# A change to a kernel

A Trainium2 kernel in Tile for eight cores. Each change is traced through the code before it is run; then its result is given, and at the end why.

## The inputs

From the reference program:

~~~python
D_MODEL = 2048
BATCH = 1
SEQ = 512
DEPTH = 1
HEAD_DIM = 128
ROPE_THETA = 10000.0
BLOCK = 128
A_PATTERNS = ((128, 1), (512, 4), (2048, 16))
A_HEADS_PER_GROUP = 4
A_GROUPS = len(A_PATTERNS)
A_HEADS = A_HEADS_PER_GROUP * A_GROUPS
A_QKV = A_HEADS * HEAD_DIM
A_OUT = A_HEADS_PER_GROUP * HEAD_DIM
B_Q_HEADS = 8
B_KV_HEADS = 2
B_GROUP = B_Q_HEADS // B_KV_HEADS
B_WINDOW = 128
B_Q = B_Q_HEADS * HEAD_DIM
B_KV = B_KV_HEADS * HEAD_DIM
IN_COLS = 3 * A_QKV + B_Q + 2 * B_KV + 2 * D_MODEL
PEER_HEADS = 8
PEER_QDIM = 256
PEER_HALF = PEER_QDIM // 2
N_KEYS = 128
N_EXPERTS = N_KEYS * N_KEYS
PEER_TOPK = 16
PEER_CHUNK = 128
PLE_DIM = 256
LN_EPS = 1e-5
DN_ALPHA = (2 * DEPTH) ** 0.25
DN_BETA = (8 * DEPTH) ** -0.25
kernel_name = "hybrid_dilated_swa_peer_deepnorm"
_drawn_inputs = setup_float32
def setup_float32(seed: int = 0) -> dict:
    key = jax.random.key(0)
    ks = jax.random.split(key, 18)
    f = jnp.float32
    def nrm(k, shape, scale):
        return jax.random.normal(k, shape, f) * scale
    return {
        "x": nrm(ks[0], (BATCH, SEQ, D_MODEL), 1.0),
        "p": nrm(ks[1], (DEPTH, BATCH, SEQ, PLE_DIM), 1.0),
        "w_in": nrm(ks[2], (DEPTH, D_MODEL, IN_COLS), D_MODEL ** -0.5),
        "sinks": nrm(ks[3], (DEPTH, B_Q_HEADS), 0.5),
        "w_branch_a": nrm(ks[4], (DEPTH, A_OUT, D_MODEL), A_OUT ** -0.5),
        "w_branch_b": nrm(ks[5], (DEPTH, B_Q, D_MODEL), B_Q ** -0.5),
        "w_out": nrm(ks[6], (DEPTH, D_MODEL, D_MODEL), DN_BETA * D_MODEL ** -0.5),
        "ln1_g": 1.0 + nrm(ks[7], (DEPTH, D_MODEL), 0.02),
        "ln1_b": nrm(ks[8], (DEPTH, D_MODEL), 0.02),
        "peer_wq": nrm(ks[9], (DEPTH, D_MODEL, PEER_HEADS * PEER_QDIM), D_MODEL ** -0.5),
        "peer_subkeys": nrm(ks[10], (DEPTH, PEER_HEADS, 2, N_KEYS, PEER_HALF), PEER_HALF ** -0.5),
        "peer_u": nrm(ks[11], (DEPTH, N_EXPERTS, D_MODEL), D_MODEL ** -0.5),
        "peer_v": nrm(ks[12], (DEPTH, N_EXPERTS, D_MODEL), DN_BETA * PEER_HEADS ** -0.5),
        "ple_gate": nrm(ks[13], (DEPTH, D_MODEL, D_MODEL), D_MODEL ** -0.5),
        "ple_proj": nrm(ks[14], (DEPTH, PLE_DIM, D_MODEL), DN_BETA * PLE_DIM ** -0.5),
        "ln2_g": 1.0 + nrm(ks[15], (DEPTH, D_MODEL), 0.02),
        "ln2_b": nrm(ks[16], (DEPTH, D_MODEL), 0.02),
    }
def setup_float32(seed=0):
    import zlib
    import numpy as np
    out = dict(_drawn_inputs(seed))
    spreads = {}
    factors = {'sinks': 8.0, 'ln2_g': 2.748, 'ln2_b': 2.901}
    for name, (base, spread) in spreads.items():
        noise = np.random.default_rng([zlib.crc32(name.encode()), seed]).standard_normal(out[name].shape)
        drawn = base * np.exp(spread * noise) if base else spread * noise
        out[name] = __import__('jax').numpy.asarray(drawn.astype(out[name].dtype))
    for name, factor in factors.items():
        out[name] = (out[name] * factor).astype(out[name].dtype)
    return out
def setup_inputs():
    return {k: jnp.asarray(v).astype(jnp.bfloat16) for k, v in setup_float32(0).items()}
~~~

## The kernel

This version passes the check below. Parts that the changes do not touch are left out, as marked.

~~~python
import numpy as np
import concourse.bass as bass
import concourse.tile as tile
from concourse import mybir
from concourse.kernels.custom_comms import mesh
BF = mybir.dt.bfloat16
F32 = mybir.dt.float32
U32 = mybir.dt.uint32
ALU = mybir.AluOpType
ACTF = mybir.ActivationFunctionType
AX = mybir.AxisListType
RG = [list(range(8))]
ALPHA = float(2.0 ** 0.25)
SCALE = float(128.0 ** -0.5)
NEG = -1e30
ALL = ("core_a", "core_b", "hbm")
def input_shard_spec():
    return {
        "sinks": (None, ALL),
        "w_branch_a": (None, None, ALL),
        "w_branch_b": (None, None, ALL),
        "w_out": (None, ALL, None),
# ... lines 23 to 29 left out
def _tables():
# ... lines 31 to 39 left out
    ma = np.zeros((2, 128, 1408), np.float32)
    for p in range(2):
        def g0(rel):
            d = (2 * i + p)[:, None] - (128 * rel + 2 * (blk % 64) + np.where(blk < 64, p, 1 - p))[None, :]
            return (d >= 0) & (d <= 128)
# ... lines 45 to 48 left out
        ma[p] = np.where(np.concatenate(ok, 1), 0.0, NEG)
    dq = off[:, None] - off[None, :]
    mb = np.where(np.concatenate([(dq + 128 >= 0) & (dq + 128 <= 127), (dq >= 0)], 1), 0.0, NEG)
# ... lines 52 to 54 left out
    iota = np.tile(np.arange(128, dtype=np.float32)[None, :], (128, 1))
    return rope, ma, mb.astype(np.float32), np.concatenate([ident, swap, ones, iota], 1)
def kernel(tc, ins, outs):
# ... lines 58 to 62 left out
    rope_d = nc.inline_tensor(rope_np.astype(bf), name="rope_tab")
    ma_d = nc.inline_tensor(ma_np.astype(bf), name="mask_a")
    mb_d = nc.inline_tensor(mb_np.astype(bf), name="mask_b")
    c_d = nc.inline_tensor(c_np.astype(bf), name="consts")
    pid = nc.partition_id()
    par = pid % 2
    slot = pid // 2
    kvh = pid // 4
    x_d = ins["x"][0]
    w_d = ins["w_in"][0]
    with ExitStack() as es:
        cst = es.enter_context(tc.tile_pool(name="cst", bufs=1))
        blk = es.enter_context(tc.tile_pool(name="blk", bufs=19))
        b8 = es.enter_context(tc.tile_pool(name="b8", bufs=6))
        wk = es.enter_context(tc.tile_pool(name="wk", bufs=2))
        ps = es.enter_context(tc.tile_pool(name="ps", bufs=2, space=bass.MemoryType.PSUM))
        flip = [0]
        def evac(out, in_, scale=None, act=False):
            flip[0] += 1
            if act or flip[0] % 2:
                if scale is None:
                    nc.scalar.copy(out, in_)
                else:
                    nc.scalar.mul(out, in_, scale)
            else:
                if scale is None:
                    nc.vector.tensor_copy(out, in_)
                else:
                    nc.vector.tensor_scalar(out, in_, scale, None, ALU.mult)
        def mm():
            return ps.tile([128, 512], F32, name="mm", tag="mm", bufs=4)
        def aux():
            return ps.tile([128, 512], F32, name="aux", tag="aux", bufs=2)
        def auxt():
            return ps.tile([128, 8, 128], BF, name="auxt", tag="aux", bufs=2)
        def utr():
            return ps.tile([128, 8, 128], BF, name="utr", tag="utr", bufs=2)
        def b4(shape, dt, name):
            return blk.tile(shape, dt, name=name, tag="blk")
        def t8(shape, dt, name):
            return b8.tile(shape, dt, name=name, tag="b8")
        def sm2(shape, dt, name):
            return wk.tile(shape, dt, name=name, tag="t2", bufs=6)
        def a2a(out, in_):
            mesh.tile_mesh_alltoall_device(tc, out, in_, replica_groups=RG)
        def ag(out, in_):
            mesh.tile_mesh_allgather_device(tc, out, in_, "R p f -> S p R f", replica_groups=RG)
        with tc.manual_schedule(engines={mybir.EngineType.PE}):
            clock = [0.0]
            later = []
            def after(delay, cost, fn):
                later.append((clock[0] + delay, len(later), cost, fn))
            def due(limit):
                while True:
                    ready = [e for e in later if e is not None and e[0] <= limit]
                    if not ready:
                        return
                    e = min(ready, key=lambda z: (z[0], z[1]))
                    later[e[1]] = None
                    clock[0] = max(clock[0], e[0]) + e[2]
                    e[3]()
            def pe(cost, fn, arrive=0.0):
                due(max(clock[0], arrive))
                clock[0] = max(clock[0], arrive)
                fn()
                clock[0] += cost
            fillers = []
            def hold(dst, src):
                nc.vector.tensor_copy(dst, src)
            def fill():
                while any(e is not None for e in later):
                    nxt = min(e[0] for e in later if e is not None)
                    if nxt <= clock[0] or not fillers:
                        due(max(nxt, clock[0]))
                    else:
                        cost, fn = fillers.pop(0)
                        fn()
                        clock[0] += cost
            cc = cst.tile([128, 512], BF, name="cc")
# ... lines 142 to 144 left out
            for tb in range(4):
                t = b4([128, 2048], BF, "xr")
                nc.sync.dma_start(out=t[:], in_=x_d[tb * 128:(tb + 1) * 128, :])
                xr.append(t)
            wqd = []
            v = w_d[:, bass.ds(pid * 512, 512)].rearrange("(k p) c -> p k c", p=128)
            for h in range(4):
                t = b4([128, 4, 512], BF, "wqd")
                nc.sync.dma_start(out=t[:], in_=v[:, h * 4:(h + 1) * 4, :])
                wqd.append(t)
            def load_mat(col):
                t = b4([128, 16, 128], BF, "wm")
                nc.sync.dma_start(out=t[:], in_=w_d[:, bass.ds(col, 128)].rearrange("(k p) c -> p k c", p=128))
                return t
            w_sn = load_mat(4096 + pid * 128 + kvh * 1024)
            w_qB = load_mat(4608 + pid * 128)
            def load_pair(dram, src=None):
                res = []
                v = dram.rearrange("(k p) c -> p k c", p=128)
                for h in range(2):
                    t = b4([128, 8, 256], BF, "wpair")
                    if src is not None:
                        hold(t[0:1, 0, 0:1], src)
                    nc.sync.dma_start(out=t[:], in_=v[:, h * 8:(h + 1) * 8, :])
                    res.append(t)
                return lambda k, c: res[k // 8][:, k % 8, c * 128:(c + 1) * 128]
            gw = [load_pair(w_d[:, bass.ds(6144 + n * 2048 + pid * 256, 256)]) for n in range(2)]
            xT = [t8([128, 8, 512], BF, "xT") for _ in range(2)]
            def x_block(tb):
                for h in range(2):
                    t = utr()
                    for k in range(8):
                        nc.tensor.transpose(t[:, k, :], xr[tb][:, (h * 8 + k) * 128:(h * 8 + k + 1) * 128], ident)
                    ov = xT[h][:].rearrange("p k (a m) -> p k a m", a=2)[:, :, :, tb * 64:(tb + 1) * 64]
                    evac(ov, t[:].rearrange("p k (m a) -> p k a m", a=2))
            for tb in range(4):
                pe(1.1, lambda tb=tb: x_block(tb), 4.5 + 1.7 * tb)
            rp = b4([128, 2, 1024], BF, "rp")
            hold(rp[0:1, :, 0:1024:256], xT[0][0:1, 0:2, 192:196])
            nc.scalar.dma_start(out=rp[:, :, 0:512], in_=rope_d[:, :, :].rearrange("a p t -> p a t"))
            nc.scalar.dma_start(out=rp[:, :, 512:768], in_=rope_d[:, :, bass.ds(par * 256, 256)].rearrange("a p t -> p a t"))
            nc.scalar.dma_start(out=rp[:, :, 768:1024], in_=rope_d[:, :, bass.ds(256 - par * 256, 256)].rearrange("a p t -> p a t"))
            mb = cst.tile([128, 256], BF, name="mb")
            nc.scalar.dma_start(out=mb[:], in_=mb_d[:, :])
            snk_b = cst.tile([128, 1], BF, name="snk_b")
            nc.scalar.dma_start(out=snk_b[:], in_=ins["sinks"][0:1, :].to_broadcast([128, 1]))
            ma = b4([128, 1408], BF, "ma")
            hold(ma[0:1, 0:1], xT[0][0:1, 0, 192:193])
            nc.scalar.dma_start(out=ma[:], in_=ma_d[bass.ds(par, 1), :, :].rearrange("a p t -> p (a t)"))
            snk = cst.tile([128, 2], F32, name="snk")
            nc.vector.tensor_scalar(snk[:, 0:1], snk_b[:], 1.0 / SCALE, None, ALU.mult)
            nc.vector.tensor_copy(snk[:, 1:2], snk_b[:])
            xm = cst.tile([128, 16, 64], BF, name="xm")
            for h in range(2):
                nc.vector.tensor_copy(xm[:, h * 8:(h + 1) * 8, :], xT[h][:, :, bass.ds(pid * 64, 64)])
            iot = cst.tile([128, 128, 8], BF, name="iot")
            nc.vector.tensor_copy(iot[:], iota.unsqueeze(2).to_broadcast([128, 128, 8]))
            iota8 = iot[:]
            def xall(k):
                return xT[k // 8][:, k % 8, :]
            uts, urs = [], []
            def u_fetch(src=None):
                if len(urs) < 16:
                    ec = len(urs)
                    ur = wk.tile([128, 2048], BF, name="ur", tag="ur", bufs=3)
                    if src is not None:
                        hold(ur[0:1, 0:1], src)
                    nc.sync.dma_start(out=ur[:], in_=ins["peer_u"][0][ec * 128:(ec + 1) * 128, :])
                    urs.append(ur)
            def u_load(act=False):
                ec = len(uts)
                ut = b4([128, 16, 128], BF, "ut")
                uts.append(ut)
                for h in range(2):
                    t = utr()
                    for k in range(8):
                        nc.tensor.transpose(t[:, k, :], urs[ec][:, (h * 8 + k) * 128:(h * 8 + k + 1) * 128], ident)
                    evac(ut[:, h * 8:(h + 1) * 8, :], t[:], act=act)
                u_fetch()
            wo, wbr = [], []
            lnr = cst.tile([64, 128], BF, name="lnr")
            def late_loads(src):
# ... lines 227 to 240 left out
                for _ in range(3):
                    u_fetch(src)
            zs = t8([128, 8, 512], BF, "zs")
            zr = t8([128, 8, 512], BF, "zr")
            zsn = cst.tile([128, 512], BF, name="zsn")
            zrn = t8([128, 8, 512], BF, "zrn")
            def quad(j):
                q = mm()
                for k in range(16):
                    nc.tensor.matmul(q[:], wqd[k // 4][:, k % 4, j * 128:(j + 1) * 128], xall(k), start=k == 0, stop=k == 15)
                nc.scalar.copy(zs[:, 2 * j, :], q[:])
                nc.vector.tensor_copy(zs[:, 2 * j + 1, 0:256], q[:, 256:512])
                nc.vector.tensor_copy(zs[:, 2 * j + 1, 256:512], q[:, 0:256])
            def single(w, dst):
                q = mm()
                for k in range(16):
                    nc.tensor.matmul(q[:], w[:, k, :], xall(k), start=k == 0, stop=k == 15)
                nc.scalar.copy(dst, q[:])
            zq = cst.tile([128, 512], BF, name="zq")
            for j in range(4):
                pe(4.2, lambda j=j: quad(j), 11.0 + 2.0 * j)
            a2a(zr[:], zs[:])
            pe(4.2, lambda: single(w_sn, zsn[:]), 19.0)
            ag(zrn[:], zsn[:])
            pe(4.2, lambda: single(w_qB, zq[:]), 22.0)
            def blocks(ap):
                return ap.rearrange("p (b a m) -> p a b m", b=4, a=2)
            def halves(ap):
                return ap.rearrange("p (a b m) -> p a b m", a=2, b=4)
            def roped(src, tab, dst, in_blocks):
                n, w = src.shape[1], src.shape[2]
                a = wk.tile([128, 2, 768], BF, name="ra", tag="ra")
# ... lines 273 to 275 left out
                def second():
                    for c0 in range(0, n * w, 512):
                        m = min(512, n * w - c0)
                        r = aux()
                        nc.tensor.matmul(r[:, 0:m], ident, a[:, 0, c0:c0 + m], start=True, stop=False)
                        nc.tensor.matmul(r[:, 0:m], swap, a[:, 1, c0:c0 + m], start=False, stop=True)
                        if in_blocks:
                            nc.scalar.copy(blocks(dst), halves(r[:]))
                        else:
                            nc.scalar.copy(dst[:, c0:c0 + m], r[:, 0:m])
                after(1.3, n * w * 0.001, second)
            def tokens_major(src, n, o):
                t = auxt()
                for b in range(n):
                    nc.tensor.transpose(t[:, b, :], src[:, b * 128:(b + 1) * 128], ident)
                nc.scalar.copy(o[:], t[:, 0:n, :])
            tab_t, tab_o, tab_ox = rp[:, :, 0:512], rp[:, :, 512:768], rp[:, :, 512:1024]
            qB = cst.tile([128, 512], BF, name="qB")
            kB = cst.tile([128, 512], BF, name="kB")
            vB = cst.tile([128, 4, 128], BF, name="vB")
            qAt = cst.tile([128, 768], BF, name="qAt")
            kA0 = cst.tile([128, 512], BF, name="kA0")
            kA12 = cst.tile([128, 512], BF, name="kA12")
            vA0 = cst.tile([128, 4, 128], BF, name="vA0")
            vA1 = cst.tile([128, 2, 128], BF, name="vA1")
            vA2 = cst.tile([128, 2, 128], BF, name="vA2")
            zf = zrn[:].rearrange("p r t -> p (r t)")
            def consume_a():
                roped(zr[:, 3:4, :], tab_ox, kA0[:], True)
                roped(zr[:, 0:3, 0:256], tab_o, qAt[:], False)
                roped(zr[:, 4:6, 0:256], tab_o, kA12[:], False)
                late_loads(zr[0:1, 0, 0:1])
                v_ = sm2([128, 512], BF, "v_")
                nc.vector.tensor_copy(blocks(v_[:]), halves(zr[:, 6, :]))
                after(1.5, 0.3, lambda: tokens_major(v_[:], 4, vA0))
                after(0.5, 0.15, lambda: tokens_major(zr[:, 7, 0:256], 2, vA1))
            def consume_b():
                roped(zq[:].unsqueeze(1), tab_t, qB[:], True)
                kz = sm2([128, 512], BF, "kz")
# ... lines 315 to 324 left out
            def nat(t, b):
                return t[:, b * 128:(b + 1) * 128]
            def attend(kind, pieces, mask, init, dst, done=None):
                n = len(pieces)
                w = n * 128
                sm = wk.tile([128, 896], F32, name="sm", tag="w4", bufs=3)
                mx = wk.tile([128, 5], F32, name="mx", tag="mx", bufs=6)
                for c0 in range(0, n, 4):
                    s = mm()
                    m1 = min(n, c0 + 4)
                    for m in range(c0, m1):
                        nc.tensor.matmul(s[:, (m - c0) * 128:(m - c0 + 1) * 128], pieces[m][0], pieces[m][1], start=True, stop=True)
                    last = m1 == n
                    sl = slice(c0 * 128, m1 * 128)
                    nc.vector.tensor_tensor_reduce(sm[:, sl], s[:, 0:(m1 - c0) * 128], mask[:, sl], 1.0, init if c0 == 0 else mx[:, 4:5],
                                                   ALU.add, ALU.max, mx[:, 0:1] if last else mx[:, 4:5])
                nc.vector.tensor_scalar(mx[:, 1:2], mx[:, 0:1], -SCALE, None, ALU.mult)
                pb = sm2([128, 896], BF, "pb")
                nc.scalar.activation(pb[:, 0:w], sm[:, 0:w], ACTF.Exp, bias=mx[:, 1:2], scale=SCALE, accum_out=mx[:, 2:3])
                if kind == "b":
                    nc.scalar.activation(mx[:, 3:4], snk[:, 1:2], ACTF.Exp, bias=mx[:, 1:2])
                    nc.vector.tensor_tensor(mx[:, 2:3], mx[:, 2:3], mx[:, 3:4], ALU.add)
                nc.vector.reciprocal(mx[:, 2:3], mx[:, 2:3])
                def second():
                    t = auxt()
                    for m in range(n):
                        nc.tensor.transpose(t[:, m, :], pb[:, m * 128:(m + 1) * 128], ident)
                    pt = sm2([128, 7, 128], BF, "pt")
                    evac(pt[:, 0:n, :], t[:, 0:n, :])
                    def third():
                        o = aux()
                        for m in range(n):
                            nc.tensor.matmul(o[:, 0:128], pt[:, m, :], pieces[m][2], start=m == 0, stop=m == n - 1)
                        ob = wk.tile([128, 128], BF, name="ob", tag="ob", bufs=3)
                        nc.vector.tensor_scalar(ob[:], o[:, 0:128], mx[:, 2:3], None, ALU.mult)
                        def fourth():
                            t2 = auxt()
                            nc.tensor.transpose(t2[:, 0, :], ob[:], ident)
                            nc.scalar.copy(dst, t2[:, 0, :] if kind == "a" else t2[:, 0, :].rearrange("p (a m) -> p a m", a=2))
                            if done is not None:
                                done()
                        after(0.6 + n * 0.07, 0.07, fourth)
                    after(0.6 + n * 0.18, n * 0.07, third)
                after(1.2 + n * 0.35, n * 0.07, second)
            osA = cst.tile([128, 256], BF, name="osA")
            osB = cst.tile([128, 512], BF, name="osB")
            orA = b4([128, 8, 256], BF, "orA")
            orB = t8([128, 8, 512], BF, "orB")
            ob_v = osB[:].rearrange("p (a m) -> p a m", a=2)
            def attend_b(b):
                pcs = [(nat(qB, b), nat(kB, kb), vB[:, kb, :]) for kb in ((b - 1, b) if b else (0,))]
                attend("b", pcs, mb[:, (0 if b else 128):256], snk[:, 0:1], ob_v[:, :, b * 64:(b + 1) * 64],
                       (lambda: (ag(orB[:], osB[:]), after(4.0, 0.0, lambda: None))) if b == 3 else None)
            def attend_a(u):
                sl = slice(u * 128, (u + 1) * 128)
                pcs = [(qAt[:, sl], nat(kA0, kb), vA0[:, kb, :]) for kb in ((1, 2, 3) if u else (0, 1))]
                for g in (1, 2):
                    for kb in range(u + 1):
                        qo, ko = g * 256, (g - 1) * 256
                        pcs.append((qAt[:, qo + u * 128:qo + (u + 1) * 128], kA12[:, ko + kb * 128:ko + (kb + 1) * 128], (vA1 if g == 1 else vA2)[:, kb, :]))
                attend("a", pcs, ma[:, 512:1408] if u else ma[:, 0:512], -3e38, osA[:, sl],
                       (lambda: ag(orA[:], osA[:])) if u else None)
            after(1.0, 0.0, consume_a)
            after(3.5, 0.0, consume_b)
            after(7.5, 0.4, lambda: attend_a(0))
            after(9.8, 0.4, lambda: attend_b(0))
            after(11.0, 0.6, lambda: attend_a(1))
            after(13.2, 0.2, lambda: attend_b(1))
            after(15.2, 0.2, lambda: attend_b(2))
            after(17.2, 0.2, lambda: attend_b(3))
            sg = b4([128, 4, 512], BF, "sg")
            def gate(n, c):
                q = mm()
                st = [0]
                def part():
                    for k in range(st[0], st[0] + 4):
                        nc.tensor.matmul(q[:], gw[n](k, c), xall(k), start=k == 0, stop=k == 15)
                    st[0] += 4
                    if st[0] == 16:
                        nc.scalar.activation(sg[:, n * 2 + c, :], q[:], ACTF.Tanh, scale=0.5)
                return part
# ... lines 406 to 411 left out
            sk = wk.tile([128, 2, 128], BF, name="sk", tag="m1")
            nc.sync.dma_start(out=sk[:], in_=ins["peer_subkeys"][0][0].rearrange("c n d -> n c d"))
            pr = wk.tile([128, 4, 256], BF, name="pr", tag="w4", bufs=3)
            nc.sync.dma_start(out=pr[:], in_=ins["p"][0][0].rearrange("(b t) c -> t b c", t=128))
            lnp = cst.tile([128, 4, 16], F32, name="lnp")
            skT = cst.tile([128, 2, 128], BF, name="skT")
            pT = cst.tile([128, 2, 512], BF, name="pT")
            def tables():
                t = utr()
                nc.tensor.transpose(t[:, 0, 0:64], lnr[:], ident[0:64, 0:64])
                nc.vector.tensor_copy(lnp[:], t[:, 0, 0:64].rearrange("p (n c) -> p n c", n=4))
                t = utr()
                for c in range(2):
                    nc.tensor.transpose(t[:, c, :], sk[:, c, :], ident)
                nc.scalar.copy(skT[:], t[:, 0:2, :])
            def p_table():
                t = utr()
                for tb in range(4):
                    for h in range(2):
                        nc.tensor.transpose(t[:, h * 4 + tb, :], pr[:, tb, h * 128:(h + 1) * 128], ident)
                for c in range(2):
                    for a in range(2):
                        nc.vector.tensor_copy(pT[:, c, :].rearrange("p (h a r t) -> p a r h t", h=2, a=2, r=4)[:, a],
                                              t[:, c * 4:(c + 1) * 4, :].rearrange("p r (h t a) -> p a r h t", h=2, a=2)[:, a])
            fillers.append((0.3, tables))
            fillers.append((0.6, p_table))
            for _ in range(12):
                fillers.append((1.1, u_load))
            def layer_norm(y, n, gi, dst, cont):
                cat = wk.tile([128, 16, 2, n], BF, name="cat", tag="cat", bufs=1)
                nc.vector.tensor_copy(cat[:, :, 0, :], y)
                nc.scalar.activation(cat[:, :, 1, :], y, ACTF.Square)
                def stats():
                    st = aux()
                    for c in range(16):
                        nc.tensor.matmul(st[:, 0:2 * n], ones, cat[:, c, :, :], start=c == 0, stop=c == 15)
                    mv = wk.tile([128, 3, n], F32, name="mv", tag="mv")
                    nc.vector.tensor_copy(mv[:, 0:2, :], st[:, 0:2 * n].rearrange("p (a t) -> p a t", a=2))
                    nc.vector.tensor_tensor(mv[:, 2, :], mv[:, 0, :], mv[:, 0, :], ALU.mult)
                    nc.vector.scalar_tensor_tensor(mv[:, 1, :], mv[:, 1, :], 1e-5, mv[:, 2, :], ALU.add, ALU.subtract)
                    nc.scalar.activation(mv[:, 1, :], mv[:, 1, :], ACTF.Sqrt)
                    nc.vector.reciprocal(mv[:, 1, :], mv[:, 1, :])
                    shp = [128, 16, n]
                    nc.vector.tensor_tensor(y, y, mv[:, 0:1, :].to_broadcast(shp), ALU.subtract)
                    nc.vector.tensor_tensor(y, y, mv[:, 1:2, :].to_broadcast(shp), ALU.mult)
                    nc.vector.tensor_tensor(y, y, lnp[:, gi, :].unsqueeze(2).to_broadcast(shp), ALU.mult)
                    nc.vector.tensor_tensor(dst, y, lnp[:, gi + 1, :].unsqueeze(2).to_broadcast(shp), ALU.add)
                    after(1.5 + 0.08 * n, 0.0, cont)
                after(0.5 + 0.04 * n, 0.55, stats)
            h1f = cst.tile([128, 16, 64], F32, name="h1f")
            hT = [None, None]
            oA = orA[:].rearrange("p (j a) (r t) -> p j (a r) t", j=4, r=4)
            sgv = sg[:].rearrange("p n (r t) -> p n r t", r=8)
            def branch(h, c, mg):
                hs = slice(h * 32, (h + 1) * 32)
                y = mm()
                for i in range(8):
                    nc.tensor.matmul(y[:, 256:512], wbr[1][:, i, c * 128:(c + 1) * 128],
                                     orB[:, i, :].rearrange("p (r t) -> p r t", r=8)[:, :, hs], start=i == 0, stop=i == 7)
                for j in range(4):
                    nc.tensor.matmul(y[:, 0:256], wbr[0][:, j, c * 128:(c + 1) * 128], oA[:, j, :, hs], start=j == 0, stop=j == 3)
                m1 = wk.tile([128, 2, 256], BF, name="m1", tag="m1")
                for a in range(2):
                    nc.vector.scalar_tensor_tensor(m1[:, a, :].rearrange("p (r t) -> p r t", r=8), sgv[:, a * 2 + c, :, hs], 1.0,
                                                   y[:, a * 256:(a + 1) * 256].rearrange("p (r t) -> p r t", r=8), ALU.add, ALU.mult)
                nc.vector.tensor_tensor(mg[:, c, :], m1[:, 0, :], m1[:, 1, :], ALU.add)
            def w_out_part(c2, mg, ms):
                q = mm()
                for ci in range(2):
                    c = c2 * 2 + ci
                    for k in range(2):
                        nc.tensor.matmul(q[:, ci * 256:(ci + 1) * 256], wo[k][:, c * 128:(c + 1) * 128], mg[:, k, :], start=k == 0, stop=k == 1)
                evac(ms[:, :, c2 * 2:c2 * 2 + 2, :], q[:].rearrange("p (c s t) -> p s c t", c=2, s=8), 0.5)
            def mixed(h, mr):
# ... lines 486 to 491 left out
                h1s = wk.tile([128, 16, 32], BF, name="h1s", tag="h1s", bufs=1)
                def cont():
                    hT[h] = t8([128, 8, 512], BF, "hT")
                    ag(hT[h][:], h1s[:].rearrange("p c t -> p (c t)"))
                    nc.vector.tensor_tensor(y, y, lnp[:, 1, :].unsqueeze(2).to_broadcast([128, 16, 32]), ALU.add)
                    after(5.2, 4.2, lambda: queries(h))
                layer_norm(y, 32, 0, h1s[:], cont)
            def hk(h, k):
                return hT[h][:, :, k * 32:(k + 1) * 32]
            tv = cst.tile([128, 4, 2, 16], F32, name="tv")
            ti = cst.tile([128, 4, 2, 16], U32, name="ti")
            bv = cst.tile([128, 4, 16], F32, name="bv")
            bi = cst.tile([128, 4, 16], U32, name="bi")
            gs = cst.tile([128, 4, 2], F32, name="gs")
            pk = cst.tile([128, 4, 3, 16], BF, name="pk")
            ksend = cst.tile([16, 3, 512], BF, name="ksend")
            iota16 = iota8[:, 0:16, 0]
            gr = [None, None]
            def top16(vals, idx, src, scratch):
                nc.vector.max(vals[:, 0:8], src)
                nc.vector.max_index(idx[:, 0:8], vals[:, 0:8], src)
                nc.vector.match_replace(scratch, vals[:, 0:8], src, -3e38)
                nc.vector.max(vals[:, 8:16], scratch)
                nc.vector.max_index(idx[:, 8:16], vals[:, 8:16], scratch)
            def queries(h):
                qT = sm2([128, 2, 256], BF, "qT")
                q = mm()
                for c in range(2):
                    for k in range(16):
                        nc.tensor.matmul(q[:, c * 256:(c + 1) * 256], wq(k, c), hk(h, k), start=k == 0, stop=k == 15)
                nc.scalar.copy(qT[:], q[:].rearrange("p (c t) -> p c t", c=2))
                after(4.2 + 1.0, 0.3, lambda: scores(h, qT))
            def scores(h, qT):
# ... lines 525 to 542 left out
                ge = wk.tile([128, 2, 16], F32, name="ge", tag="ge")
# ... lines 544 to 548 left out
                tif = wk.tile([128, 2, 2, 16], F32, name="tif", tag="tif")
                nc.vector.tensor_copy(tif[:], ti[:, hb])
                ab = wk.tile([128, 2, 32], U32, name="ab", tag="ab")
                abf = wk.tile([128, 2, 32], F32, name="abf", tag="abf")
# ... lines 553 to 556 left out
                eq = wk.tile([128, 2, 32, 16], F32, name="eq", tag="w4", bufs=3)
                for c in range(2):
# ... lines 559 to 562 left out
                    idf = wk.tile([128, 32], F32, name="idf", tag="idf")
# ... lines 564 to 566 left out
            def pack(h):
                t = auxt()
                for tl in range(2):
                    for c in range(3):
                        nc.tensor.transpose(t[0:16, c * 2 + tl, :], pk[:, h * 2 + tl, c, :], ident)
                nc.vector.tensor_copy(ksend[:, :, h * 256:(h + 1) * 256], t[0:16, 0:6, :].rearrange("p (c b) t -> p c (b t)", c=3))
                kr = wk.tile([128, 3, 32], BF, name="kr", tag="kr")
                mesh.tile_mesh_alltoall_device(tc, kr[:], ksend[:, :, h * 256:(h + 1) * 256], "R k c (S t) -> S (R k) c t", replica_groups=RG)
                gsd = t8([128, 8, 16, 32], BF, "gsd")
                for t0 in range(0, 32, 8):
                    after((20.0 if h == 0 else 14.0) + t0 * 0.3, 0.6, lambda t0=t0: one_hot(h, t0, kr, gsd))
            def one_hot(h, t0, kr, gsd):
                oh = wk.tile([128, 2, 128, 8], BF, name="oh", tag="w4", bufs=3)
                for c in range(2):
                    nc.vector.tensor_tensor(oh[:, c], kr[:, c:c + 1, t0:t0 + 8].to_broadcast([128, 128, 8]), iota8, ALU.is_equal)
                nc.vector.tensor_tensor(oh[:, 0], oh[:, 0], kr[:, 2:3, t0:t0 + 8].to_broadcast([128, 128, 8]), ALU.mult)
                for e in range(2):
                    q = aux()
                    for i in range(4):
                        nc.tensor.matmul(q[:, i * 128:(i + 1) * 128], oh[:, 1, :, e * 4 + i], oh[:, 0, :, e * 4 + i], start=True, stop=True)
                    a = t0 + e * 4
                    evac(act=True, out=gsd[:].rearrange("p s l t -> p (s l) t")[:, :, a:a + 4], in_=q[:].rearrange("p (t i) -> p i t", t=4))
                if t0 == 24:
                    g = t8([128, 8, 16, 32], BF, "gr")
                    a2a(g[:].rearrange("p s l t -> p s (l t)"), gsd[:].rearrange("p s l t -> p s (l t)"))
                    gr[h] = g
                    for fn in on_gate[h]:
                        fn()
            def embed(c, pls):
                q = mm()
                for h in range(2):
                    for k in range(16):
                        nc.tensor.matmul(q[:, h * 256:(h + 1) * 256], pg(k, c), hk(h, k), start=k == 0, stop=k == 15)
                th = sm2([128, 512], BF, "th")
                nc.scalar.activation(th[:], q[:], ACTF.Tanh, scale=0.5)
                r = aux()
                for k in range(2):
                    nc.tensor.matmul(r[:], pj[:, k, c * 128:(c + 1) * 128], pT[:, k, :], start=k == 0, stop=k == 1)
                for h in range(2):
                    hc = slice(h * 256, (h + 1) * 256)
                    nc.vector.scalar_tensor_tensor(pls[h][:, :, c, :], th[:, hc].rearrange("p (s t) -> p s t", s=8), 1.0,
                                                   r[:, hc].rearrange("p (s t) -> p s t", s=8), ALU.add, ALU.mult)
            def embed_add(h, pls):
                plr = sm2([128, 8, 64], BF, "plr")
                a2a(plr[:], pls[h][:].rearrange("p s c t -> p s (c t)"))
                v = h1f[:, :, h * 32:(h + 1) * 32]
                nc.vector.scalar_tensor_tensor(v, v, 2.0 * ALPHA, plr[:].rearrange("p s (c t) -> p (s c) t", c=2), ALU.mult, ALU.add)
            on_gate = [[], []]
            gls = []
            def weigh(h, ec, gl):
                gv = gr[h][:, :, ec, :]
                nc.vector.tensor_tensor(gv, gv, gl[:, h * 256:(h + 1) * 256].rearrange("p (r t) -> p r t", r=8), ALU.mult)
            def expert(ec):
                q = mm()
                for h in range(2):
                    for k in range(16):
                        nc.tensor.matmul(q[:, h * 256:(h + 1) * 256], uts[ec][:, k, :], hk(h, k), start=k == 0, stop=k == 15)
                if ec % 4 == 0:
                    gls.append(b4([128, 4, 512], BF, "gl"))
                gl = gls[-1][:, ec % 4, :]
                nc.scalar.activation(gl, q[:], ACTF.Gelu)
                for h in range(2):
                    if gr[h] is None:
                        on_gate[h].append(lambda h=h: weigh(h, ec, gl))
                    else:
                        weigh(h, ec, gl)
            for h in range(2):
                mg = wk.tile([128, 2, 256], BF, name="mg", tag="mg")
# ... lines 635 to 637 left out
                    fill()
                for c in range(2):
                    pe(1.6, lambda c=c: branch(h, c, mg))
                pe(1.1, fillers.pop(0)[1])
                for c2 in range(8):
                    pe(0.55, lambda c2=c2: w_out_part(c2, mg, ms))
                a2a(mr[:], ms[:].rearrange("p s c t -> p s (c t)"))
                after(5.2, 2.1, lambda h=h, mr=mr: mixed(h, mr))
            pj = cst.tile([128, 2, 256], BF, name="pj")
            nc.sync.dma_start(out=pj[:], in_=ins["ple_proj"][0].rearrange("(k p) c -> p k c", p=128))
            pg = load_pair(ins["ple_gate"][0], mg[0:1, 0, 0:1])
            while hT[1] is None:
                nxt = min(e[0] for e in later if e is not None)
                if fillers and nxt > clock[0]:
                    cost, fn = fillers.pop(0)
                    fn()
                    clock[0] += cost
                else:
                    due(max(nxt, clock[0]))
            hready = clock[0] + 5.0
            while fillers:
                cost, fn = fillers.pop(0)
                pe(cost, fn)
            pls = [wk.tile([128, 8, 2, 32], BF, name="pls", tag="m1") for _ in range(2)]
            due(max(hready, clock[0]))
            for c in range(2):
                pe(4.8, lambda c=c: embed(c, pls), hready)
            for h in range(2):
                embed_add(h, pls)
            vt = []
            def v_fetch():
                ec = len(vt)
                if ec < 16:
                    t = b4([128, 2048], BF, "vt")
                    nc.sync.dma_start(out=t[:], in_=ins["peer_v"][0][ec * 128:(ec + 1) * 128, :])
                    vt.append(t)
            for ec in range(16):
                if len(uts) < 16:
                    pe(1.1, lambda: u_load(True))
                else:
                    v_fetch()
                pe(4.2, lambda ec=ec: expert(ec))
            while len(vt) < 16:
                v_fetch()
            o_v = outs[0][0].rearrange("(r4 b i a) d -> b a r4 i d", r4=4, b=4, i=16, a=2)
            def v_part(b, c4, snd):
                bs = slice((b % 2) * 16, (b % 2) * 16 + 16)
                q = mm()
                for ci in range(4):
                    c = c4 * 4 + ci
                    for ec in range(16):
                        nc.tensor.matmul(q[:, ci * 128:(ci + 1) * 128], vt[ec][:, c * 128:(c + 1) * 128],
                                         gr[b // 2][:, :, ec, bs], start=ec == 0, stop=ec == 15)
                evac(snd[:, :, c4 * 4:(c4 + 1) * 4, :], q[:].rearrange("p (c s i) -> p s c i", c=4, s=8))
            def finish_block(b, rcv):
                q = aux()
                for r in range(8):
                    nc.tensor.matmul(q[:, 0:256], ident, rcv[:, r, :], start=r == 0, stop=r == 7)
                y2 = wk.tile([128, 16, 16], F32, name="y2", tag="mg")
                nc.vector.scalar_tensor_tensor(y2[:], h1f[:, :, b * 16:(b + 1) * 16], 0.5, q[:, 0:256].rearrange("p (c i) -> p c i", c=16), ALU.mult, ALU.add)
                h2 = wk.tile([128, 16, 16], BF, name="h2", tag="h2")
                def cont():
                    fr = wk.tile([128, 8, 256], BF, name="fr", tag="w4", bufs=3)
                    ag(fr[:], h2[:].rearrange("p i c -> p (i c)"))
                    after(3.6, 1.1, lambda: write_block(b, fr))
                layer_norm(y2[:], 16, 2, h2[:].rearrange("p i c -> p c i"), cont)
            def write_block(b, fr):
                frv = fr[:].rearrange("p r (i c) -> p (r i) c", c=16)
                fo = wk.tile([128, 2048], BF, name="fo", tag="w4", bufs=3)
                for h in range(2):
                    t = utr()
                    for c in range(8):
                        nc.tensor.transpose(t[:, c, :], frv[:, :, h * 8 + c], ident)
                    evac(fo[:, h * 1024:(h + 1) * 1024], t[:].rearrange("p c d -> p (c d)"))
                nc.sync.dma_start(out=o_v[b, 0], in_=fo[0:64, :])
                nc.scalar.dma_start(out=o_v[b, 1], in_=fo[64:128, :])
            for b in range(4):
                snd = wk.tile([128, 8, 16, 16], BF, name="snd", tag="w4", bufs=3)
                for c4 in range(4):
                    pe(4.25, lambda c4=c4: v_part(b, c4, snd))
                rcv = wk.tile([128, 8, 256], BF, name="rcv", tag="w4", bufs=3)
# ... lines 719 to 722 left out
~~~

## The check

Each version is built for the chip and then run in the instruction-level simulator with its race detector on. The run must end, and the outputs must be finite and agree with the reference within bounds. A version can fail by a data race, a semaphore race, a deadlock, NaN or inf, wrong values, a read of memory that it has not written, or a refusal by the build. The simulator fills memory that was never written with NaN and refuses most reads of bytes that still belong to an earlier tile. Tile gives a tile its slot at its first write; tiles of one tag take their slots in the order in which the code first writes them, while other ready work may be reordered; a deadlock over slots is found when the kernel is built.

## Change 1, to the kernel above

~~~diff
--- before.py
+++ after.py
@@ -103,10 +103,14 @@
             return b8.tile(shape, dt, name=name, tag="b8")
         def sm2(shape, dt, name):
             return wk.tile(shape, dt, name=name, tag="t2", bufs=6)
-        def a2a(out, in_):
-            mesh.tile_mesh_alltoall_device(tc, out, in_, replica_groups=RG)
+        turn = [0]
+        def stream():
+            turn[0] += 1
+            return f"s{turn[0] % 4}"
+        def a2a(out, in_, pattern=None):
+            mesh.tile_mesh_alltoall_device(tc, out, in_, pattern, replica_groups=RG, stream=stream())
         def ag(out, in_):
-            mesh.tile_mesh_allgather_device(tc, out, in_, "R p f -> S p R f", replica_groups=RG)
+            mesh.tile_mesh_allgather_device(tc, out, in_, "R p f -> S p R f", replica_groups=RG, stream=stream())
         with tc.manual_schedule(engines={mybir.EngineType.PE}):
             clock = [0.0]
             later = []
@@ -146,18 +150,10 @@
                 t = b4([128, 2048], BF, "xr")
                 nc.sync.dma_start(out=t[:], in_=x_d[tb * 128:(tb + 1) * 128, :])
                 xr.append(t)
-            wqd = []
-            v = w_d[:, bass.ds(pid * 512, 512)].rearrange("(k p) c -> p k c", p=128)
-            for h in range(4):
-                t = b4([128, 4, 512], BF, "wqd")
-                nc.sync.dma_start(out=t[:], in_=v[:, h * 4:(h + 1) * 4, :])
-                wqd.append(t)
             def load_mat(col):
                 t = b4([128, 16, 128], BF, "wm")
                 nc.sync.dma_start(out=t[:], in_=w_d[:, bass.ds(col, 128)].rearrange("(k p) c -> p k c", p=128))
                 return t
-            w_sn = load_mat(4096 + pid * 128 + kvh * 1024)
-            w_qB = load_mat(4608 + pid * 128)
             def load_pair(dram, src=None):
                 res = []
                 v = dram.rearrange("(k p) c -> p k c", p=128)
@@ -168,32 +164,38 @@
                     nc.sync.dma_start(out=t[:], in_=v[:, h * 8:(h + 1) * 8, :])
                     res.append(t)
                 return lambda k, c: res[k // 8][:, k % 8, c * 128:(c + 1) * 128]
+            w_sn = load_mat(4096 + pid * 128 + kvh * 1024)
+            rp = b4([128, 2, 1024], BF, "rp")
+            nc.sync.dma_start(out=rp[:, :, 0:512], in_=rope_d[:, :, :].rearrange("a p t -> p a t"))
+            nc.sync.dma_start(out=rp[:, :, 512:768], in_=rope_d[:, :, bass.ds(par * 256, 256)].rearrange("a p t -> p a t"))
+            nc.sync.dma_start(out=rp[:, :, 768:1024], in_=rope_d[:, :, bass.ds(256 - par * 256, 256)].rearrange("a p t -> p a t"))
+            w_qB = load_mat(4608 + pid * 128)
+            wqd = []
+            v = w_d[:, bass.ds(pid * 512, 512)].rearrange("(k p) c -> p k c", p=128)
+            for h in range(4):
+                t = b4([128, 4, 512], BF, "wqd")
+                nc.sync.dma_start(out=t[:], in_=v[:, h * 4:(h + 1) * 4, :])
+                wqd.append(t)
+            mb = cst.tile([128, 256], BF, name="mb")
+            nc.sync.dma_start(out=mb[:], in_=mb_d[:, :])
+            snk_b = cst.tile([128, 1], BF, name="snk_b")
+            nc.sync.dma_start(out=snk_b[:], in_=ins["sinks"][0:1, :].to_broadcast([128, 1]))
+            ma = b4([128, 1408], BF, "ma")
+            nc.sync.dma_start(out=ma[:], in_=ma_d[bass.ds(par, 1), :, :].rearrange("a p t -> p (a t)"))
+            snk = cst.tile([128, 2], F32, name="snk")
+            nc.vector.tensor_scalar(snk[:, 0:1], snk_b[:], 1.0 / SCALE, None, ALU.mult)
+            nc.vector.tensor_copy(snk[:, 1:2], snk_b[:])
             gw = [load_pair(w_d[:, bass.ds(6144 + n * 2048 + pid * 256, 256)]) for n in range(2)]
             xT = [t8([128, 8, 512], BF, "xT") for _ in range(2)]
             def x_block(tb):
                 for h in range(2):
-                    t = utr()
+                    t = utr() if h else auxt()
                     for k in range(8):
                         nc.tensor.transpose(t[:, k, :], xr[tb][:, (h * 8 + k) * 128:(h * 8 + k + 1) * 128], ident)
                     ov = xT[h][:].rearrange("p k (a m) -> p k a m", a=2)[:, :, :, tb * 64:(tb + 1) * 64]
                     evac(ov, t[:].rearrange("p k (m a) -> p k a m", a=2))
             for tb in range(4):
                 pe(1.1, lambda tb=tb: x_block(tb), 4.5 + 1.7 * tb)
-            rp = b4([128, 2, 1024], BF, "rp")
-            hold(rp[0:1, :, 0:1024:256], xT[0][0:1, 0:2, 192:196])
-            nc.scalar.dma_start(out=rp[:, :, 0:512], in_=rope_d[:, :, :].rearrange("a p t -> p a t"))
-            nc.scalar.dma_start(out=rp[:, :, 512:768], in_=rope_d[:, :, bass.ds(par * 256, 256)].rearrange("a p t -> p a t"))
-            nc.scalar.dma_start(out=rp[:, :, 768:1024], in_=rope_d[:, :, bass.ds(256 - par * 256, 256)].rearrange("a p t -> p a t"))
-            mb = cst.tile([128, 256], BF, name="mb")
-            nc.scalar.dma_start(out=mb[:], in_=mb_d[:, :])
-            snk_b = cst.tile([128, 1], BF, name="snk_b")
-            nc.scalar.dma_start(out=snk_b[:], in_=ins["sinks"][0:1, :].to_broadcast([128, 1]))
-            ma = b4([128, 1408], BF, "ma")
-            hold(ma[0:1, 0:1], xT[0][0:1, 0, 192:193])
-            nc.scalar.dma_start(out=ma[:], in_=ma_d[bass.ds(par, 1), :, :].rearrange("a p t -> p (a t)"))
-            snk = cst.tile([128, 2], F32, name="snk")
-            nc.vector.tensor_scalar(snk[:, 0:1], snk_b[:], 1.0 / SCALE, None, ALU.mult)
-            nc.vector.tensor_copy(snk[:, 1:2], snk_b[:])
             xm = cst.tile([128, 16, 64], BF, name="xm")
             for h in range(2):
                 nc.vector.tensor_copy(xm[:, h * 8:(h + 1) * 8, :], xT[h][:, :, bass.ds(pid * 64, 64)])
@@ -203,6 +205,7 @@
             def xall(k):
                 return xT[k // 8][:, k % 8, :]
             uts, urs = [], []
+            hT = [None, None]
             def u_fetch(src=None):
                 if len(urs) < 16:
                     ec = len(urs)
@@ -219,7 +222,7 @@
                     t = utr()
                     for k in range(8):
                         nc.tensor.transpose(t[:, k, :], urs[ec][:, (h * 8 + k) * 128:(h * 8 + k + 1) * 128], ident)
-                    evac(ut[:, h * 8:(h + 1) * 8, :], t[:], act=act)
+                    evac(ut[:, h * 8:(h + 1) * 8, :], t[:], act=act or hT[0] is not None)
                 u_fetch()
             wo, wbr = [], []
             lnr = cst.tile([64, 128], BF, name="lnr")
@@ -244,10 +247,15 @@
             zr = t8([128, 8, 512], BF, "zr")
             zsn = cst.tile([128, 512], BF, name="zsn")
             zrn = t8([128, 8, 512], BF, "zrn")
-            def quad(j):
-                q = mm()
-                for k in range(16):
+            quads = {}
+            def quad(j, part):
+                if part == 0:
+                    quads[j] = mm()
+                q = quads[j]
+                for k in range(part * 4, part * 4 + 4):
                     nc.tensor.matmul(q[:], wqd[k // 4][:, k % 4, j * 128:(j + 1) * 128], xall(k), start=k == 0, stop=k == 15)
+                if part < 3:
+                    return
                 nc.scalar.copy(zs[:, 2 * j, :], q[:])
                 nc.vector.tensor_copy(zs[:, 2 * j + 1, 0:256], q[:, 256:512])
                 nc.vector.tensor_copy(zs[:, 2 * j + 1, 256:512], q[:, 0:256])
@@ -257,12 +265,9 @@
                     nc.tensor.matmul(q[:], w[:, k, :], xall(k), start=k == 0, stop=k == 15)
                 nc.scalar.copy(dst, q[:])
             zq = cst.tile([128, 512], BF, name="zq")
-            for j in range(4):
-                pe(4.2, lambda j=j: quad(j), 11.0 + 2.0 * j)
-            a2a(zr[:], zs[:])
-            pe(4.2, lambda: single(w_sn, zsn[:]), 19.0)
+            pe(4.2, lambda: single(w_sn, zsn[:]), 13.0)
             ag(zrn[:], zsn[:])
-            pe(4.2, lambda: single(w_qB, zq[:]), 22.0)
+            pe(4.2, lambda: single(w_qB, zq[:]), 17.2)
             def blocks(ap):
                 return ap.rearrange("p (b a m) -> p a b m", b=4, a=2)
             def halves(ap):
@@ -371,10 +376,20 @@
             orA = b4([128, 8, 256], BF, "orA")
             orB = t8([128, 8, 512], BF, "orB")
             ob_v = osB[:].rearrange("p (a m) -> p a m", a=2)
+            left = [4, 2]
+            def done_b():
+                left[0] -= 1
+                if left[0] == 0:
+                    ag(orB[:], osB[:])
+            def done_a():
+                left[1] -= 1
+                if left[1] == 0:
+                    ag(orA[:], osA[:])
+                    after(3.0, 0.0, lambda: None)
             def attend_b(b):
                 pcs = [(nat(qB, b), nat(kB, kb), vB[:, kb, :]) for kb in ((b - 1, b) if b else (0,))]
                 attend("b", pcs, mb[:, (0 if b else 128):256], snk[:, 0:1], ob_v[:, :, b * 64:(b + 1) * 64],
-                       (lambda: (ag(orB[:], osB[:]), after(4.0, 0.0, lambda: None))) if b == 3 else None)
+                       done_b)
             def attend_a(u):
                 sl = slice(u * 128, (u + 1) * 128)
                 pcs = [(qAt[:, sl], nat(kA0, kb), vA0[:, kb, :]) for kb in ((1, 2, 3) if u else (0, 1))]
@@ -383,15 +398,17 @@
                         qo, ko = g * 256, (g - 1) * 256
                         pcs.append((qAt[:, qo + u * 128:qo + (u + 1) * 128], kA12[:, ko + kb * 128:ko + (kb + 1) * 128], (vA1 if g == 1 else vA2)[:, kb, :]))
                 attend("a", pcs, ma[:, 512:1408] if u else ma[:, 0:512], -3e38, osA[:, sl],
-                       (lambda: ag(orA[:], osA[:])) if u else None)
-            after(1.0, 0.0, consume_a)
-            after(3.5, 0.0, consume_b)
-            after(7.5, 0.4, lambda: attend_a(0))
-            after(9.8, 0.4, lambda: attend_b(0))
-            after(11.0, 0.6, lambda: attend_a(1))
-            after(13.2, 0.2, lambda: attend_b(1))
-            after(15.2, 0.2, lambda: attend_b(2))
-            after(17.2, 0.2, lambda: attend_b(3))
+                       done_a)
+            after(5.5, 0.0, consume_b)
+            for b in range(4):
+                after(10.0 + 2.2 * b, 0.3, lambda b=b: attend_b(b))
+            for j in range(4):
+                for part in range(4):
+                    pe(1.05, lambda j=j, part=part: quad(j, part))
+            a2a(zr[:], zs[:])
+            after(4.2, 0.0, consume_a)
+            after(7.0, 0.4, lambda: attend_a(1))
+            after(8.2, 0.4, lambda: attend_a(0))
             sg = b4([128, 4, 512], BF, "sg")
             def gate(n, c):
                 q = mm()
@@ -436,7 +453,7 @@
             fillers.append((0.3, tables))
             fillers.append((0.6, p_table))
             for _ in range(12):
-                fillers.append((1.1, u_load))
+                fillers.append((1.9, u_load))
             def layer_norm(y, n, gi, dst, cont):
                 cat = wk.tile([128, 16, 2, n], BF, name="cat", tag="cat", bufs=1)
                 nc.vector.tensor_copy(cat[:, :, 0, :], y)
@@ -459,7 +476,6 @@
                     after(1.5 + 0.08 * n, 0.0, cont)
                 after(0.5 + 0.04 * n, 0.55, stats)
             h1f = cst.tile([128, 16, 64], F32, name="h1f")
-            hT = [None, None]
             oA = orA[:].rearrange("p (j a) (r t) -> p j (a r) t", j=4, r=4)
             sgv = sg[:].rearrange("p n (r t) -> p n r t", r=8)
             def branch(h, c, mg):
@@ -571,10 +587,10 @@
                         nc.tensor.transpose(t[0:16, c * 2 + tl, :], pk[:, h * 2 + tl, c, :], ident)
                 nc.vector.tensor_copy(ksend[:, :, h * 256:(h + 1) * 256], t[0:16, 0:6, :].rearrange("p (c b) t -> p c (b t)", c=3))
                 kr = wk.tile([128, 3, 32], BF, name="kr", tag="kr")
-                mesh.tile_mesh_alltoall_device(tc, kr[:], ksend[:, :, h * 256:(h + 1) * 256], "R k c (S t) -> S (R k) c t", replica_groups=RG)
+                a2a(kr[:], ksend[:, :, h * 256:(h + 1) * 256], "R k c (S t) -> S (R k) c t")
                 gsd = t8([128, 8, 16, 32], BF, "gsd")
                 for t0 in range(0, 32, 8):
-                    after((20.0 if h == 0 else 14.0) + t0 * 0.3, 0.6, lambda t0=t0: one_hot(h, t0, kr, gsd))
+                    after((30.0 if h == 0 else 16.0) + t0 * 0.3, 0.6, lambda t0=t0: one_hot(h, t0, kr, gsd))
             def one_hot(h, t0, kr, gsd):
                 oh = wk.tile([128, 2, 128, 8], BF, name="oh", tag="w4", bufs=3)
                 for c in range(2):
@@ -638,7 +654,8 @@
                     fill()
                 for c in range(2):
                     pe(1.6, lambda c=c: branch(h, c, mg))
-                pe(1.1, fillers.pop(0)[1])
+                if h == 0:
+                    pe(0.3, lambda: None)
                 for c2 in range(8):
                     pe(0.55, lambda c2=c2: w_out_part(c2, mg, ms))
                 a2a(mr[:], ms[:].rearrange("p s c t -> p s (c t)"))
@@ -654,16 +671,9 @@
                     clock[0] += cost
                 else:
                     due(max(nxt, clock[0]))
-            hready = clock[0] + 5.0
-            while fillers:
-                cost, fn = fillers.pop(0)
-                pe(cost, fn)
+            fillers.clear()
             pls = [wk.tile([128, 8, 2, 32], BF, name="pls", tag="m1") for _ in range(2)]
-            due(max(hready, clock[0]))
-            for c in range(2):
-                pe(4.8, lambda c=c: embed(c, pls), hready)
-            for h in range(2):
-                embed_add(h, pls)
+            due(clock[0] + 5.0)
             vt = []
             def v_fetch():
                 ec = len(vt)
@@ -677,6 +687,11 @@
                 else:
                     v_fetch()
                 pe(4.2, lambda ec=ec: expert(ec))
+                if ec in (9, 10):
+                    pe(4.8, lambda c=ec - 9: embed(c, pls))
+                    if ec == 10:
+                        for h in range(2):
+                            embed_add(h, pls)
             while len(vt) < 16:
                 v_fetch()
             o_v = outs[0][0].rearrange("(r4 b i a) d -> b a r4 i d", r4=4, b=4, i=16, a=2)
~~~

### Trace

1. Inventory, in diff order.
 - `a2a`/`ag` gain `stream=stream()`, names s1, s2, s3, s0 in turn; `a2a` gains `pattern`.
 - Loads: `w_sn`, `rp`, `w_qB`, `wqd`, `mb`, `snk_b`, `ma` are reordered onto the sync queue; both `hold`s on `rp` and `ma` go (tag blk, 19 slots).
 - `x_block` half 0 transposes into `auxt()` (tag aux, 2 banks).
 - `hT` is defined earlier; `u_load` reads it for `act`.
 - `quad` is split into four parts; the singles run first; `ag(zrn)` precedes `a2a(zr)`.
 - `done_a`/`done_b` count completions; consume_b and the attend_b calls come before the quads, consume_a after.
 - `u_load` filler cost becomes 1.9; the one-hot delays become 30 and 16.
 - The forced filler pop is removed, with a no-op `pe` for h == 0; `fillers.clear()`; embed moves after experts 9 and 10.

2. Streams. Every core runs the same trace, so call number i has the same stream name everywhere. The pack exchange passes its pattern in the same fourth position as before; the others pass `None` there. How the library treats `stream` is not printed, and the Trainium skill does not say; no printed line contradicts its use.

3. Initial blk slots: xr 4, w_sn 1, rp 1, w_qB 1, wqd 4, ma 1, gw 4 = 16, under 19. Can the sync queue block before the transposes? Not for a slot: no load needs a released slot. The removed `hold` lines only delayed DMAs; `rp` and `ma` are still fully written (columns 0:512, 512:768, 768:1024; 1408 columns) before their readers, and Tile tracks those dependences. `snk` on the Vector engine waits only for the `snk_b` DMA.

4. PSUM banks: mm 4 + aux 2 + utr 2 = 8, unchanged. `auxt()` is [128, 8, 128] bf16, 2048 bytes, one bank. The `ident` slice comes from `cc`, loaded earlier in unprinted lines that the diff does not touch. In the split quad, `quads[j] = mm()` at part 0; parts cover k = 0..3, 4..7, 8..11, 12..15, with start at k == 0 and stop at k == 15. Does an attend between parts clear the open group's bits? Each `first_mm` clears a whole bank by quadrant, per the Trainium skill's PSUM page, but `s = mm()` is another tile and so another bank. One quad is open and an attend needs at most two mm tiles, released by the Vector reduction: 3 of 4. Evacuation happens only at `part == 3`.

5. Trace order on the simulated clock, with X = 0 after w_qB. consume_b is due at 5.5 and runs at about 6.3, at a part boundary. Its rope seconds are due 1.3 later, 7.6; attend_b(0) is due at 10. `due` takes the smallest time first, so qB and kB are traced before their reader. Part of consume_b is left out, so the vB and vA2 delays are unseen; vB is read only in `third`, at least 2 µs after attend_b.

6. The quads end near 20.3. `a2a(zr)` is traced, then consume_a is due at 24.5 and attend_a(1) at 27.3. With gate parts of about 1.05 (those lines are left out), consume_a runs near 24.9 and its rope seconds are due at 26.2, before 27.3. `tokens_major` is due at 25.4 and 26.4. The reads of qAt, kA0 and kA12 therefore follow their writes. attend_a(1) preceding attend_a(0) changes nothing: their `dst` slices are disjoint.

7. Gathers: `left = [4, 2]`; each `fourth` copies into `dst` and then calls done, so the last call alone issues `ag`, after every slice is traced. No early gather is possible, whichever block finishes last.

8. Does `tables` still run before `lnp` is read? Previously a pop after the branches guaranteed it; now only `fill()` does. Walking on: attend_a(1) runs near 30.3, second due 34.4, third 38.0, fourth 40.05, run at about 40.1. `done_a` adds an entry due near 43.15. Sixteen gate parts plus interleaved costs end near 42.25. Since 43.15 > 42.25, `fill` pops `tables` (0.3, to 42.55) and then `p_table` (0.6). Both are traced before mixed(0), which is due over 13 µs later. The margin is under 1 µs and rests on the unseen gate costs. Without that gap, stats could precede `tables` and read unwritten `lnp`; on this count it does not.

9. Do fillers run before `late_loads` fills `urs` and `lnr`? Fill comes after the gates, and consume_a ran at 24.9, so `urs` has its first entries.

10. `fillers.clear()`: can `uts[ec]` be missing? With n tiles at loop entry, iteration ec has min(16, n + ec + 1) loaded, which exceeds ec for 0, 8 and 15. All `u_fetch` DMAs precede the first `v_fetch` on sync, so a vt waiting for a slot cannot block a ur.

11. blk in the expert loop. With n = 12: at ec = 4 there are ut 12, vt 1, gl 2, pg 2 = 17; at ec = 8 ut 8, vt 5, gl 3, pg 2 = 18; pg is released after ec = 10; at ec = 12 ut 4, vt 9, gl 4 = 17. Smaller n gives less. Could orA starve behind ut tiles? The count in step 8 runs no u_load before `ag(orA)`.

12. At the end, 16 vt need gl released, which needs `weigh` and hence both `gr`. pack(1)'s unseen delay plus 16 + 7.2 lands tens of microseconds before the expert loop (67 plus about 20) closes, so `gr[1]` is set when `v_part` slices it. Tag b8: hT 2, gsd 2, gr 2 = 6, exactly the slots; six earlier tiles (xT, zrn, zs, zr, orB) are last read by gates, consume and branch, all earlier on the PE.

13. Moved embed: `hk` needs both hT, set by the while loop; pT comes from `p_table`; pg and pj are loaded earlier. pls holds both m1 slots, and no later m1 user precedes embed_add. embed_add updates h1f after both `cont`s (hT[1] is set inside the second, whose addition is traced there) and before finish_block. The values are unchanged.

14. Weighing: no certain fault is found. The riskiest access is the `lnp` read, closed by `after(3.0, 0.0, lambda: None)`, which keeps `fill` open for `tables`; next come the unprinted stream semantics. The forecast is that the version passes.

Verdict before the run: it passes the check (chance of passing: 70 in 100).

### Result

The version passed the check.

## Why change 1 passed

A near version read memory that it had not written, or went out of bounds:

~~~text
concourse.bass_interp.WorkerFailure: Worker process crashed during simulation: 1 (exit code 1), 2 (exit code 1), 3 (exit code 1), 4 (exit code 1), 5 (exit code 1), 6 (exit code 1), 7 (exit code 1), 8 (exit code 1)
Worker 1 raised RuntimeError: Attempt to read data for sbuf tensor osA_306 (id: 45) accessed memory that's partially uninitialized
(The other workers' errors are in this exception's `raised`, and on stderr.)
~~~

From that version to this one (the hunks that bear on the fault; 5 others are left out):

~~~diff
--- before.py
+++ after.py
@@ -376,8 +377,18 @@
             orB = t8([128, 8, 512], BF, "orB")
             ob_v = osB[:].rearrange("p (a m) -> p a m", a=2)
+            left = [4, 2]
+            def done_b():
+                left[0] -= 1
+                if left[0] == 0:
+                    ag(orB[:], osB[:])
+            def done_a():
+                left[1] -= 1
+                if left[1] == 0:
+                    ag(orA[:], osA[:])
+                    after(3.0, 0.0, lambda: None)
             def attend_b(b):
                 pcs = [(nat(qB, b), nat(kB, kb), vB[:, kb, :]) for kb in ((b - 1, b) if b else (0,))]
                 attend("b", pcs, mb[:, (0 if b else 128):256], snk[:, 0:1], ob_v[:, :, b * 64:(b + 1) * 64],
-                       (lambda: ag(orB[:], osB[:])) if b == 3 else None)
+                       done_b)
             def attend_a(u):
                 sl = slice(u * 128, (u + 1) * 128)
@@ -388,8 +399,8 @@
                         pcs.append((qAt[:, qo + u * 128:qo + (u + 1) * 128], kA12[:, ko + kb * 128:ko + (kb + 1) * 128], (vA1 if g == 1 else vA2)[:, kb, :]))
                 attend("a", pcs, ma[:, 512:1408] if u else ma[:, 0:512], -3e38, osA[:, sl],
-                       (lambda: (ag(orA[:], osA[:]), after(3.0, 0.0, lambda: None))) if u == 0 else None)
-            after(0.0, 0.0, consume_b)
+                       done_a)
+            after(5.5, 0.0, consume_b)
             for b in range(4):
-                after(4.5 + 2.2 * b, 0.3, lambda b=b: attend_b(b))
+                after(10.0 + 2.2 * b, 0.3, lambda b=b: attend_b(b))
             for j in range(4):
                 for part in range(4):
~~~

The easiest place to break was the gather of `osA`, which two chains write: `attend_a(1)` fills columns 128:256 and `attend_a(0)` fills 0:128. The change starts u = 1 first, at 7.0, and u = 0 at 8.2, but u = 1 has 7 pieces and u = 0 has 4. From the printed delays, leaving out costs and queueing, the remaining steps of u = 1 take 3.65 + 1.86 + 1.09 = 6.6 and those of u = 0 take 2.6 + 1.32 + 0.88 = 4.8. Their fourths are thus due at 13.6 and 13.0, so the later-started chain likely finishes first.

The near version hung `ag(orA[:], osA[:])` on u = 0 alone. Its gather was therefore traced before the copy into columns 128:256, and a dependency that Tile draws from the accesses cannot point to a write not yet traced. The message agrees: `osA_306` was "partially uninitialized". It names the tile but not the columns; the missing half must be 128:256, because `fourth` of u = 0 writes columns 0:128 just before it issues the gather. The near version's own start times for the two chains are not printed.

The passing version gives both chains `done_a`. `left[1]` starts at 2, and only the call that brings it to 0 issues the gather, whichever chain ends first. `done_b` does the same for the four `osB` slices. The deciding rule comes from the code's trace order together with the message on uninitialised reads.

On a chip. No chip run of this version is shown, and a pass in the simulator leaves that open.

The trace in hindsight. The forecast was right. Step 7 decided it: "the last call alone issues `ag`" holds for either finishing order, and the near version's failure is what that counter excludes. The trace did not compute the order, nominally 13.0 against 13.6.

Step 14 ranks the `lnp` read as the riskiest access. That is a judgement which the pass does not test; the near run broke at the gather of `osA`, which the counter protects in this version. Step 6's reason, that the `dst` slices are disjoint, is incomplete: it does not cover the gather that reads both slices, and step 7 supplies that.

Step 12 is false in "last read by gates, consume and branch, all earlier on the PE": `zs` is last read by `a2a(zr[:], zs[:])`, and `zr[:, 6, :]` by a Vector `tensor_copy`. The slot conclusion stands.

Steps 5, 6, 8, 9, 12 and 13 lean on left-out lines or estimated clocks. The pass settles the doubts over `lnp` and the stream names for the simulator only.

To carry over. When a change reorders delayed chains that fill slices of one tile, add up each chain's remaining delays and check that the collective reading the tile is issued by whichever chain finishes last, not by the one started last.
